# A change to a kernel

A Trainium2 kernel in raw Bass. Each change is traced through the code before it is run; then its result is given, and at the end why.

## The inputs

From the reference program:

~~~python
D_MODEL = 1024
BATCH = 1
SEQ = 1024
DEPTH = 1
CONV_CH = D_MODEL
CONV_WIDTH = 31
HEAD_DIM = 128
HEADS_PER_GROUP = 4
ATTN_GROUPS = ((128, 1), (512, 4), (2048, 16))
N_GROUPS = len(ATTN_GROUPS)
N_ATTN_HEADS = HEADS_PER_GROUP * N_GROUPS
ATTN_WIDTH = N_ATTN_HEADS * HEAD_DIM
ATTN_OUT_WIDTH = HEADS_PER_GROUP * HEAD_DIM
BLOCK = 128
D_FF = 2816
EPS = 1e-6
IN_WIDTH = 2 * CONV_CH + 3 * ATTN_WIDTH + 2 * D_MODEL
kernel_name = "hybrid_conformer_dilated_attn_block"
_drawn_inputs = setup_inputs
def setup_inputs(seed: int = 0) -> dict:
    key = jax.random.key(seed)
    ks = jax.random.split(key, 24)
    def w(k, shape, fan_in):
        return jax.random.normal(k, shape, jnp.float32) * (fan_in ** -0.5)
    def gain(k, shape):
        return 1.0 + 0.02 * jax.random.normal(k, shape, jnp.float32)
    def small(k, shape):
        return 0.02 * jax.random.normal(k, shape, jnp.float32)
    Lr = DEPTH
    return {
        "x": jax.random.normal(ks[0], (BATCH, SEQ, D_MODEL), jnp.float32),
        "ffn1_norm": gain(ks[1], (Lr, D_MODEL)),
        "ffn1_w_gate": w(ks[2], (Lr, D_MODEL, D_FF), D_MODEL),
        "ffn1_w_up": w(ks[3], (Lr, D_MODEL, D_FF), D_MODEL),
        "ffn1_w_down": w(ks[4], (Lr, D_FF, D_MODEL), D_FF),
        "mix_norm": gain(ks[5], (Lr, D_MODEL)),
        "w_in": w(ks[6], (Lr, D_MODEL, IN_WIDTH), D_MODEL),
        "conv_dw_kernel": w(ks[7], (Lr, CONV_WIDTH, CONV_CH), CONV_WIDTH),
        "conv_dw_bias": small(ks[8], (Lr, CONV_CH)),
        "conv_ln_gain": gain(ks[9], (Lr, CONV_CH)),
        "conv_ln_bias": small(ks[10], (Lr, CONV_CH)),
        "conv_w_out": w(ks[11], (Lr, CONV_CH, D_MODEL), CONV_CH),
        "attn_w_out": w(ks[12], (Lr, ATTN_OUT_WIDTH, D_MODEL), ATTN_OUT_WIDTH),
        "w_o": w(ks[13], (Lr, D_MODEL, D_MODEL), D_MODEL),
        "ffn2_norm": gain(ks[14], (Lr, D_MODEL)),
        "ffn2_w_gate": w(ks[15], (Lr, D_MODEL, D_FF), D_MODEL),
        "ffn2_w_up": w(ks[16], (Lr, D_MODEL, D_FF), D_MODEL),
        "ffn2_w_down": w(ks[17], (Lr, D_FF, D_MODEL), D_FF),
        "final_norm": gain(ks[18], (D_MODEL,)),
    }
def setup_inputs(seed=0):
    import zlib
    import numpy as np
    out = dict(_drawn_inputs(seed))
    spreads = {}
    factors = {'ffn1_norm': 6.014,
     'mix_norm': 6.257,
     'conv_dw_bias': 34.26,
     'conv_ln_gain': 172.755,
     'conv_ln_bias': 177.68,
     'ffn2_norm': 28.902,
     'final_norm': 24.284}
    for name, (base, spread) in spreads.items():
        noise = np.random.default_rng([zlib.crc32(name.encode()), seed]).standard_normal(out[name].shape)
        drawn = base * np.exp(spread * noise) if base else spread * noise
        out[name] = __import__('jax').numpy.asarray(drawn.astype(out[name].dtype))
    for name, factor in factors.items():
        out[name] = (out[name] * factor).astype(out[name].dtype)
    return out
~~~

## The kernel

This version passes the check below. Parts that the changes do not touch are left out, as marked.

~~~python
from contextlib import ExitStack
import numpy as np
import concourse.bass as bass
from concourse import mybir
F32 = mybir.dt.float32
F32R = mybir.dt.float32r
ALU = mybir.AluOpType
ACT = mybir.ActivationFunctionType
AXX = mybir.AxisListType.X
P = 128
SEQ = 1024
D_MODEL = 1024
KT = D_MODEL // P
HALF = 512
D_FF = 2816
CHUNKS = D_FF // (2 * P)
TAPS = 31
PAD = TAPS - 1
ZROW = PAD + SEQ
SLOTS = 4
GROUPS = 3
DILATION = (1, 4, 16)
SCALE = float(P) ** -0.5
EPS = 1e-6
MASKED = 1e30
NBLK = SEQ // P
PAIRS = NBLK // 2
FFN_SLABS = 6 * CHUNKS
A_SLABS = 2 * KT
B_UNITS = 22
SLAB_A = FFN_SLABS
SLAB_B = SLAB_A + A_SLABS
SLAB_C = SLAB_B + 2 * B_UNITS
SLAB_D = SLAB_C + KT
SLAB_E = SLAB_D + 4
SLAB_F = SLAB_E + KT
SLAB_G = SLAB_F + KT
N_SLABS = SLAB_G + FFN_SLABS
V_NORM1, V_MIX, V_NORM2, V_FINAL, V_LNG, V_LNB, V_DWB = range(0, 56, 8)
V_TAPS = 56
N_VEC = V_TAPS + KT * TAPS
C_IDENT, C_MEAN = 0, P
N_CONST = 2 * P
N_SLOPES = SLOTS * GROUPS
N_DIST = 512 + 256
def build_block(nc, w_slabs, x_in, vecs, consts, slopes_in, dists, out):
    x_kept = nc.dram_tensor("x_kept", (KT, P, SEQ), F32, kind="Internal").ap()
    o_kept = nc.dram_tensor("o_kept", (SLOTS, GROUPS, P, SEQ), F32, kind="Internal").ap()
    factors_kept = nc.dram_tensor("factors_kept", (SLOTS, GROUPS, SEQ), F32, kind="Internal").ap()
    gates_kept = nc.dram_tensor("gates_kept", (2 * KT, P, SEQ), F32, kind="Internal").ap()
    with ExitStack() as ctx:
        def alloc(name, shape, dt=F32, scope=ctx):
            return scope.enter_context(nc.sbuf_tensor(name, shape, dt))
        def sem(name):
            return ctx.enter_context(nc.semaphore(name))
        raw = alloc("raw", [P, 2, 1024])
        w_hi = [alloc(f"w_hi{i}", [P, 1024], F32R) for i in range(2)]
        w_lo = [alloc(f"w_lo{i}", [P, 1024], F32R) for i in range(2)]
# ... lines 59 to 61 left out
        acc = alloc("acc", [P, SEQ])
        gbuf = alloc("gbuf", [P, 2, HALF])
        hid = alloc("hid", [P, 2, HALF])
        vec = alloc("vec", [P, N_VEC])
        const = alloc("const", [P, N_CONST])
# ... lines 67 to 70 left out
        with ExitStack() as mixer:
            zbuf = alloc("zbuf", [P, KT + 1, ZROW], scope=mixer)
            slopes = alloc("slopes", [P, N_SLOPES], scope=mixer)
            m_stat = alloc("m_stat", [P, SLOTS, GROUPS, NBLK], scope=mixer)
            d_stat = alloc("d_stat", [P, SLOTS, GROUPS, NBLK], scope=mixer)
            with ExitStack() as attention:
                dist = alloc("dist", [P, N_DIST], scope=attention)
# ... lines 78 to 85 left out
            with ExitStack() as ahead:
                o_ahead = []
                for name in ("a_hi", "a_lo"):
                    alloc(f"slots_0_1_of_{name}", [P, 2, SEQ], scope=ahead)
                    o_ahead.append(alloc(f"o_under_{name}", [P, 4, HALF], scope=ahead))
            with ExitStack() as merging:
                a_hi = alloc("a_hi", [P, SLOTS, SEQ], F32R, scope=merging)
                a_lo = alloc("a_lo", [P, SLOTS, SEQ], F32R, scope=merging)
                m_rows = alloc("m_rows", [P, GROUPS, SEQ], scope=merging)
                d_rows = alloc("d_rows", [P, GROUPS, SEQ], scope=merging)
                y_mean = alloc("y_mean", [P, SEQ], scope=merging)
        x_t = alloc("x_t", [P, KT, SEQ])
        with ExitStack() as ffn:
            f_hi = alloc("f_hi", [P, 2, SEQ], F32R, scope=ffn)
            f_lo = alloc("f_lo", [P, 2, SEQ], F32R, scope=ffn)
        with ExitStack() as mixed:
            alloc("gap", [P, KT * (ZROW - SEQ) + 16], scope=mixed)
            mx_hi = alloc("mx_hi", [P, KT, SEQ], F32R, scope=mixed)
            mx_lo = alloc("mx_lo", [P, KT, SEQ], F32R, scope=mixed)
        dist_full = dist[:, 0:512]
        dist_diag = dist[:, 512:768].rearrange("p (a k) -> p a k", a=2)
        o_after = d_rows[:, :, :].rearrange("p g (r t) -> p r g t", r=2)
        factor_back = m_rows[:, :, :].rearrange("p g (r t) -> p r g t", r=2)
        y_square = zbuf[:, KT, 0:SEQ].rearrange("p (h t) -> p h t", h=2)
        ps = ctx.enter_context(nc.psum_tensor("ps", [P, 8, HALF], F32))
        def bank(b):
            return ps[:, b, :]
        slab_loaded = [sem(f"slab_loaded{i}") for i in range(2)]
        slab_rounded, slab_split, slab_used = sem("slab_rounded"), sem("slab_split"), sem("slab_used")
        one_made = sem("one_made")
        vec_loaded, const_loaded, slopes_loaded, dist_loaded = (
            sem("vec_loaded"), sem("const_loaded"), sem("slopes_loaded"), sem("dist_loaded"))
        x_loaded = [[sem(f"x_loaded{d}_{h}") for h in range(2)] for d in range(KT)]
        x_back = [sem(f"x_back{d}") for d in range(KT)]
        x_stored = sem("x_stored")
        gate_ready, gate_scaled, gate_act, gate_weighted = (
            sem("gate_ready"), sem("gate_scaled"), sem("gate_act"), sem("gate_weighted"))
        up_ready, gated, f_rounded, f_ready = (
            sem("up_ready"), sem("gated"), sem("f_rounded"), sem("f_ready"))
        down_ready, down_added = sem("down_ready"), sem("down_added")
        prep_scaled, prep_rounded, prep_ready = sem("prep_scaled"), sem("prep_rounded"), sem("prep_ready")
        squared, square_added = sem("squared"), sem("square_added")
        mean_ready, mean_shifted, root_ready, rstd_ready = (
            sem("mean_ready"), sem("mean_shifted"), sem("root_ready"), sem("rstd_ready"))
        conv_step, ysum_added = sem("conv_step"), sem("ysum_added")
        proj_ready, proj_used = sem("proj_ready"), sem("proj_used")
        side_act = sem("side_act")
        side_stored = [sem(f"side_stored{h}") for h in range(2)]
        scores_ready, s_made, max_made, max_negated = (
            sem("scores_ready"), sem("s_made"), sem("max_made"), sem("max_negated"))
        p_ready, pt_turned, pt_ready = sem("p_ready"), sem("pt_turned"), sem("pt_ready")
        o_ready, o_saved, o_stored = sem("o_ready"), sem("o_saved"), sem("o_stored")
        v_turned, v_ready = sem("v_turned"), sem("v_ready")
        rows_turned, rows_ready, row_step, weights_ready = (
            sem("rows_turned"), sem("rows_ready"), sem("row_step"), sem("weights_ready"))
        exp_ready = sem("exp_ready")
        mean_saved = sem("mean_saved")
        ymean_ready, centred, ysquared, ysquare_added = (
            sem("ymean_ready"), sem("centred"), sem("ysquared"), sem("ysquare_added"))
        factors_stored, factor_used, merge_step = sem("factors_stored"), sem("factor_used"), sem("merge_step")
        factor_loaded = [sem(f"factor_loaded{i}") for i in range(2)]
# ... lines 147 to 151 left out
        ya_ready, ya_used = sem("ya_ready"), sem("ya_used")
        yc_ready, yc_gated, mixed_made, mx_rounded, mx_ready = (
            sem("yc_ready"), sem("yc_gated"), sem("mixed_made"), sem("mx_rounded"), sem("mx_ready"))
        wo_ready, wo_added = sem("wo_ready"), sem("wo_added")
        final_made, out_stored = sem("final_made"), sem("out_stored")
        rstd_spread = sem("rstd_spread")
        def tokens(h):
            return slice(h * HALF, (h + 1) * HALF)
        def down_tile(i):
            return 4 * (i // 8) + i % 4, i // 4 % 2
        def tile_major(i):
            return i // 2, i % 2
        def o_back(n):
            return o_ahead[n][:, 0:GROUPS] if n < 2 else o_after[:, n % 2]
        def half_major(i):
            return i % KT, i // KT
        def split_natural(ap, dil, h):
            return ap.rearrange("p (i r) -> p r i", r=dil) if dil > 1 else ap
        def split_permuted(ap, dil, h):
            if dil == 1:
                return ap[:, tokens(h)]
            n = HALF // dil
            return ap.rearrange("p (r i) -> p r i", r=dil)[:, :, h * n:(h + 1) * n]
        def pair_in_natural(ap, dil, j):
            if dil == 1:
                return ap[:, 2 * P * j:2 * P * (j + 1)]
            n = 2 * P * dil // SEQ
            v = ap.rearrange("p (i r) -> p r i", r=dil)
            return v[:, n * j:n * (j + 1), :]
        def pair_psum(ap, dil):
            n = 2 * P * dil // SEQ
            return ap.rearrange("p (r i) -> p r i", r=n) if dil > 1 else ap
        def has_prev(g, b):
            return (b > 0, b % 2 == 1, False)[g]
        def pair_span(g, j, x):
            if g == 2:
                return x.rearrange("p (a k) -> p a k", a=2)[:, :, P:2 * P]
            return x if has_prev(g, 2 * j) else x[:, P:512]
        block = ctx.enter_context(nc.Block())
        @block.sync
# ... lines 192 to 207 left out
        def _(pool):
            nc.gpsimd.memset(one[:, :], 1.0).then_inc(one_made, 1)
            pool.wait_ge(one_made, 1)
            def split(it, i):
                pool.wait_ge(slab_loaded[i], it * 16 + 16)
                nc.gpsimd.tensor_tensor(w_hi[i][:, :], raw[:, i], one[:, :].to_broadcast([P, 1024]), ALU.mult).then_inc(slab_rounded, 1)
                pool.wait_ge(slab_rounded, it * 2 + (i + 1))
                nc.gpsimd.tensor_tensor(w_lo[i][:, :], raw[:, i], w_hi[i][:, :].bitcast(F32),
                                        ALU.subtract).then_inc(slab_split, 1)
            for i in range(2):
                split(0, i)
            def split_next(it, i):
                pool.wait_ge(slab_used, it * 2 + i)
                split(it, i)
            def centre(i):
                d, h = tile_major(i)
                pool.wait_ge(mean_saved, h + 1)
                nc.gpsimd.tensor_tensor(zbuf[:, d, tokens(h)], zbuf[:, d, tokens(h)], y_mean[:, tokens(h)],
                                        ALU.subtract).then_inc(centred, 1)
            def add_ysquare(i):
                d, h = tile_major(i)
                pool.wait_ge(ysquared, i + 1)
                if d == 0:
                    nc.gpsimd.tensor_copy(acc[:, tokens(h)], y_square[:, h]).then_inc(ysquare_added, 1)
                else:
                    pool.wait_ge(ysquare_added, i - 1)
                    nc.gpsimd.tensor_tensor(acc[:, tokens(h)], acc[:, tokens(h)], y_square[:, h],
                                            ALU.add).then_inc(ysquare_added, 1)
            with pool.Fori(1, SLAB_C // 2) as it:
                for i in range(2):
                    split_next(it, i)
            sums_before = (0, 0, 2, 4, 6, 8, 11, 14, 17)
            for n in range(8):
                split_next(SLAB_C // 2 + n // 2, n % 2)
                for i in range(sums_before[n], sums_before[n + 1]):
                    if i < 16:
                        centre(i)
                    if 1 <= i <= 16:
                        add_ysquare(i - 1)
            with pool.Fori(SLAB_C // 2 + 4, N_SLABS // 2) as it:
                for i in range(2):
                    split_next(it, i)
        @block.tensor
        def _(pe):
            def products(dst, slot, cols, moving, done, opens_slab=False, before=None):
                last = len(cols) - 1
                for k, (c, (m_hi, m_lo)) in enumerate(zip(cols, moving)):
                    if before is not None:
                        before(k)
                    first = pe.matmul(dst, w_hi[slot][:, c], m_hi, start=(k == 0), stop=False)
                    if opens_slab and k == 0:
                        first.then_inc(slab_used, 1)
                    pe.matmul(dst, w_hi[slot][:, c], m_lo, start=False, stop=False)
                    end = pe.matmul(dst, w_lo[slot][:, c], m_hi, start=False, stop=(k == last))
                end.then_inc(done, 1)
            def model_products(dst, slot, h, done, a=h_hi, b=h_lo, before=None):
                products(dst, slot, [slice(k * P, (k + 1) * P) for k in range(KT)],
                         [(a[:, k, tokens(h)], b[:, k, tokens(h)]) for k in range(KT)],
                         done, opens_slab=(h == 0), before=before)
            def tiles_made(made, n, where, h):
                count = {where(i): n + i + 1 for i in range(16)}
                return lambda k: pe.wait_ge(made, count[k, h])
            def statistics(n, src_ready, banks=(6, 7), done=mean_ready):
                pe.wait_ge(const_loaded, 16)
                pe.wait_ge(src_ready, n)
                for h in range(2):
                    pe.matmul(bank(banks[h]), mean_ones, acc[:, tokens(h)],
                              start=True, stop=True).then_inc(done, 1)
            def gated_chunk(c, slab, free, after_two=None, making=None):
                for f in range(2):
                    for w, done in enumerate((gate_ready, up_ready)):
                        for h in range(2):
                            if h == 0:
                                pe.wait_ge(slab_split, slab + (2 * f + w + 1))
                            free(4 * f + 2 * w + h)
                            model_products(bank(4 * f + 2 * w + h), w, h, done,
                                           before=making(h) if making and f + w == 0 else None)
                    if f == 0 and after_two is not None:
                        after_two()
# ... lines 287 to 302 left out
            def first_free(sem_before, count, b, n):
                if b >= 6:
                    pe.wait_ge(mean_shifted, 2 * n + b - 5)
                elif sem_before is not None:
                    pe.wait_ge(sem_before, count + b)
# ... lines 308 to 311 left out
            def first_statistics(sem_before, count, n):
                pe.wait_ge(sem_before, count)
                statistics(n, square_added)
# ... lines 315 to 321 left out
            def proj_half(b, u, h):
                hu = 2 * u + h
                if h == 0:
                    pe.wait_ge(slab_split, b * B_UNITS + (SLAB_B + u + 1))
                if hu > 3:
                    pe.wait_ge(proj_used, b * 44 + (hu - 3))
                else:
                    pe.wait_ge(gate_scaled if hu < 2 else gated, 4 * (CHUNKS + 3) + hu % 2 + 1)
                if hu == 3:
                    pe.wait_ge(proj_used, b * 43 + 1)
                model_products(bank(hu % 4), u % 2, h, proj_ready)
            def attend(b, m, p):
# ... lines 334 to 358 left out
                if p < PAIRS:
                    pe.wait_ge(proj_used, b * 44 + (6 * m + 4))
                    if 4 * m + p:
                        pe.wait_ge(s_made, a4 + p)
# ... lines 363 to 370 left out
                if p < 2:
                    pe.wait_ge(proj_used, b * 44 + (6 * m + 6))
                    if 2 * m + p:
                        pe.wait_ge(v_ready, a2 + p)
# ... lines 375 to 378 left out
            with pe.Fori(0, 2) as b:
                for hu in range(2 * B_UNITS):
# ... lines 381 to 384 left out
                    if 6 <= hu < 42:
                        attend(b, hu // 6 - 1, hu % 6)
                pe.wait_ge(proj_used, b * 44 + 43)
            def stat_rows(i):
                src = (m_stat, d_stat)[i // 3]
                if i == 1:
                    pe.wait_ge(mean_saved, 2)
                if i > 1:
                    pe.wait_ge(rows_ready, i - 1)
                for blk in range(NBLK):
                    last = pe.transpose(ps[0:SLOTS, 4 + i % 2 * 2 + blk // 4, (blk % 4) * P:(blk % 4 + 1) * P],
                                        src[:, :, i % 3, blk], ident)
                last.then_inc(rows_turned, 1)
            for hu in range(2 * KT):
                if hu % 2 == 0:
                    pe.wait_ge(slab_split, SLAB_C + hu // 2 + 1)
                if hu < 4:
                    pe.wait_ge(proj_used, 88 + hu - 3)
                elif hu < 6:
                    pe.wait_ge(rows_ready, 5)
                else:
                    pe.wait_ge(proj_used, 88 + hu - 5)
                model_products(bank(hu % 6), hu // 2 % 2, hu % 2, proj_ready)
                if hu == 0:
                    pe.wait_ge(o_saved, 48)
                    statistics(KT + 1, ysum_added, (6, 7), ymean_ready)
                    stat_rows(0)
                if hu == 1:
                    stat_rows(1)
                    stat_rows(2)
                if hu == 2:
                    stat_rows(3)
                    stat_rows(4)
                    stat_rows(5)
                if hu == 15:
                    pe.wait_ge(rows_ready, 6)
                    statistics(16, ysquare_added)
            pe.wait_ge(slab_split, SLAB_D + 1)
            for k in range(SLOTS):
                for i in range(4):
                    d, h = tile_major(i)
                    c = slice(k * 256 + d * P, k * 256 + (d + 1) * P)
                    if k == 0:
                        pe.wait_ge(proj_used, 101 + i)
                    if d == 0:
                        pe.wait_ge(a_ready, 2 * k + h + 1)
                    first = pe.matmul(bank(i), w_hi[0][:, c], a_hi[:, k, tokens(h)], start=(k == 0), stop=False)
                    if k == 0 and i == 0:
                        first.then_inc(slab_used, 1)
                    pe.matmul(bank(i), w_hi[0][:, c], a_lo[:, k, tokens(h)], start=False, stop=False)
                    end = pe.matmul(bank(i), w_lo[0][:, c], a_hi[:, k, tokens(h)], start=False,
                                    stop=(k == SLOTS - 1))
                    if k == SLOTS - 1:
                        end.then_inc(ya_ready, 1)
            for i in range(4, 16):
                d, h = tile_major(i)
                if i % 4 == 0:
                    pe.wait_ge(slab_split, SLAB_D + i // 4 + 1)
                if i < 6:
                    pe.wait_ge(proj_used, 95 + i)
                elif i < 8:
                    pe.wait_ge(mean_shifted, 6)
                else:
                    pe.wait_ge(ya_used, i - 7)
                products(bank(i % 8), i // 4 % 2,
                         [slice(k * 256 + (d % 2) * P, k * 256 + (d % 2 + 1) * P) for k in range(SLOTS)],
                         [(a_hi[:, k, tokens(h)], a_lo[:, k, tokens(h)]) for k in range(SLOTS)],
                         ya_ready, opens_slab=(i % 4 == 0))
            for i in range(16):
                if i % 2 == 0:
                    pe.wait_ge(slab_split, SLAB_E + i // 2 + 1)
                if i < 8:
                    pe.wait_ge(ya_used, i + 9)
                else:
                    pe.wait_ge(yc_gated, i - 7)
                model_products(bank(i % 8), i // 2 % 2, i % 2, yc_ready,
                               before=tiles_made(norm_ready, 0, tile_major, i) if i < 2 else None)
            for i in range(16):
                if i % 2 == 0:
                    pe.wait_ge(slab_split, SLAB_F + i // 2 + 1)
                if i < 8:
                    pe.wait_ge(yc_gated, i + 9)
                else:
                    pe.wait_ge(wo_added, i - 7)
                model_products(bank(i % 8), i // 2 % 2, i % 2, wo_ready, mx_hi, mx_lo,
                               before=tiles_made(mx_ready, 0, tile_major, i) if i < 2 else None)
            ffn_chunk(CHUNKS + 4, CHUNKS, SLAB_G, lambda b: first_free(wo_added, 9, b, 3),
                      lambda: first_statistics(wo_added, 16, 48),
                      lambda h: tiles_made(prep_ready, 32, tile_major, h))
            with pe.Fori(CHUNKS + 1, 2 * CHUNKS) as c:
                ffn_chunk(c + 4, c, c * 6 + (SLAB_G - 6 * CHUNKS),
                          lambda b: pe.wait_ge(down_added, c * 16 + (b - 7)))
            pe.wait_ge(down_added, 32 * CHUNKS)
            pe.wait_ge(square_added, 64)
            for blk in range(NBLK):
                last = pe.matmul(ps[:, 6, blk:blk + 1], acc[:, blk * P:(blk + 1) * P], mean_ones[:, 0:1],
                                 start=True, stop=True)
            last.then_inc(mean_ready, 1)
            pe.wait_ge(rstd_ready, 9)
            for blk in range(NBLK):
                last = pe.matmul(ps[:, blk // 4, (blk % 4) * P:(blk % 4 + 1) * P],
                                 tok_rstd[:, blk:blk + 1].to_broadcast([P, P]), ident, start=True, stop=True)
                if blk % 4 == 3:
                    last.then_inc(rstd_spread, 1)
        @block.scalar
        def _(act):
            act.dma_start(vec[:, :], vecs).then_inc(vec_loaded, 16)
            for d in range(KT):
                act.dma_start(x_t[:, d, tokens(0)], x_in[d][:, tokens(0)]).then_inc(x_loaded[d][0], 16)
            def prep(n, where, squares=False):
                for i in range(16):
                    d, h = where(i)
                    act.wait_ge(prep_scaled, 16 * n + i + 1)
                    nc.scalar.activation(h_hi[:, d, tokens(h)], hid[:, i % 2], ACT.Copy).then_inc(prep_rounded, 1)
                    if n == 1 and h == 1:
                        act.dma_start(x_kept[d], x_t[:, d]).then_inc(x_stored, 16)
                    if squares:
                        square(n, i, where)
            def square(n, i, where):
                d, h = where(i)
                if i >= 2:
                    act.wait_ge(square_added, 16 * n + i - 1)
                nc.scalar.activation(gbuf[:, i % 2], x_t[:, d, tokens(h)], ACT.Square).then_inc(squared, 1)
            def squares(n, where):
                for i in range(16):
                    square(n, i, where)
            def root(n, dst=rstd):
                for h in range(2):
                    act.wait_ge(mean_shifted, 2 * n + h + 1)
                    nc.scalar.activation(dst[:, tokens(h)], dst[:, tokens(h)], ACT.Sqrt).then_inc(root_ready, 1)
            def gate(c, f, func):
                for h in range(2):
                    act.wait_ge(gate_scaled, c * 4 + (2 * f + h + 1))
                    nc.scalar.activation(gbuf[:, h], gbuf[:, h], func).then_inc(gate_act, 1)
            def ffn_chunk(c):
                for f in range(2):
                    gate(c, f, ACT.Silu)
                    for h in range(2):
                        act.wait_ge(gated, c * 4 + (2 * f + h + 1))
                        nc.scalar.activation(f_hi[:, f, tokens(h)], hid[:, h], ACT.Copy).then_inc(f_rounded, 1)
            prep(0, half_major)
            squares(0, half_major)
# ... lines 527 to 539 left out
            def side_gate(n, tile, h):
                nc.scalar.activation(gbuf[:, h], gbuf[:, h], ACT.Sigmoid).then_inc(side_act, 1)
                act.wait_ge(side_act, n)
                act.dma_start(gates_kept[tile][:, tokens(h)], gbuf[:, h]).then_inc(side_stored[h], 16)
            def attend(b, m, p):
                g = m % GROUPS
# ... lines 546 to 574 left out
            with act.Fori(0, 2) as b:
                for hu in range(6, 2 * B_UNITS):
                    if hu >= 36:
                        i = hu - 36
                        act.wait_ge(proj_used, b * 44 + (hu + 1))
                        side_gate(b * 8 + (i + 1), b * 4 + i // 2, i % 2)
                    if hu < 42:
                        attend(b, hu // 6 - 1, hu % 6)
                act.wait_ge(o_stored, b * 96 + 96)
            def side(i):
                act.wait_ge(proj_used, 89 + i)
                side_gate(17 + i, KT + i // 2, i % 2)
            def rows(i):
                dst, dil = (m_rows, d_rows)[i // 3][0:SLOTS, i % 3, :], DILATION[i % 3]
                act.wait_ge(rows_turned, i + 1)
                for h in range(2):
                    src = ps[0:SLOTS, 4 + i % 2 * 2 + h, :]
                    if dil == 1:
                        view = dst[:, tokens(h)]
                    else:
                        view = dst.rearrange("p (i r) -> p r i", r=dil)[:, h * dil // 2:(h + 1) * dil // 2, :]
                        src = src.rearrange("p (r i) -> p r i", r=dil // 2)
                    last = nc.scalar.activation(view, src, ACT.Copy)
                last.then_inc(rows_ready, 1)
            def ysquare(i):
                d, h = tile_major(i)
                act.wait_ge(centred, i + 1)
                if i >= 2:
                    act.wait_ge(ysquare_added, i - 1)
                nc.scalar.activation(y_square[:, h], zbuf[:, d, tokens(h)], ACT.Square).then_inc(ysquared, 1)
            def ysquares(first, end):
                for i in range(first, end):
                    ysquare(i)
            def merge(n):
                s, h = tile_major(n)
                act.wait_ge(merged, n + 1)
                nc.scalar.activation(a_hi[:, s, tokens(h)], o_back(n)[:, 0], ACT.Copy).then_inc(a_rounded, 1)
            def load_o(n):
                s, h = tile_major(n)
                act.dma_start(o_back(n), o_kept[s].rearrange("g e t -> e g t")[:, :, tokens(h)])\
                   .then_inc(o_back_loaded[n % 4], 16)
            def load_factors(n):
                s, h = tile_major(n)
                act.dma_start(factor_back[:, n % 2],
                              factors_kept[s:s + 1, :, tokens(h)].to_broadcast([P, GROUPS, HALF]))\
                   .then_inc(factor_loaded[n % 2], 16)
            side(0)
            for h in range(2):
                act.wait_ge(ymean_ready, h + 1)
                nc.scalar.activation(y_mean[:, tokens(h)], bank(6 + h), ACT.Copy).then_inc(mean_saved, 1)
            rows(0)
            side(1)
# ... lines 627 to 639 left out
            ysquares(3, 4)
            act.wait_ge(o_stored, 16 * SLOTS * GROUPS)
            load_o(0)
            load_o(1)
            side(4)
            ysquares(4, 6)
            act.wait_ge(weights_ready, 3)
            act.dma_start(factors_kept, m_rows[0:SLOTS, :, :]).then_inc(factors_stored, 16)
            side(5)
            act.wait_ge(factors_stored, 16)
# ... lines 650 to 670 left out
            def load_gate(n):
                if n >= 2:
                    act.wait_ge(ya_used if n < 18 else yc_gated, n - 1 if n < 18 else n - 17)
                tile, h = tile_major(n)
                act.dma_start(gbuf[:, n % 2], gates_kept[(tile + KT) % (2 * KT)][:, tokens(h)])\
                   .then_inc(gate_back[n % 2], 16)
# ... lines 677 to 680 left out
            for i in range(16):
# ... lines 682 to 685 left out
                act.wait_ge(norm_act, i + 1)
                nc.scalar.activation(h_hi[:, d, tokens(h)], hid[:, i % 2], ACT.Copy).then_inc(norm_rounded, 1)
                if i >= 1:
                    load_gate(i + 1)
            load_gate(17)
            for i in range(16):
                d, h = tile_major(i)
                act.wait_ge(mixed_made, i + 1)
                nc.scalar.activation(mx_hi[:, d, tokens(h)], hid[:, i % 2], ACT.Copy).then_inc(mx_rounded, 1)
                if i + 2 < 16:
                    load_gate(18 + i)
# ... lines 697 to 710 left out
        def _(dve):
            v = nc.vector
            def prep_scale(n, i, gain, where):
                d, h = where(i)
                if i >= 2:
                    dve.wait_ge(prep_ready, 16 * n + i - 1)
                v.tensor_scalar(hid[:, i % 2], x_t[:, d, tokens(h)], vec[:, gain + d:gain + d + 1], None,
                                ALU.mult).then_inc(prep_scaled, 1)
            def prep_rest(n, i, where):
                d, h = where(i)
                dve.wait_ge(prep_rounded, 16 * n + i + 1)
                v.tensor_tensor(h_lo[:, d, tokens(h)], hid[:, i % 2], h_hi[:, d, tokens(h)].bitcast(F32),
                                ALU.subtract).then_inc(prep_ready, 1)
            def add_square(n, i, where):
                d, h = where(i)
                dve.wait_ge(squared, 16 * n + i + 1)
                if d == 0:
                    v.tensor_copy(acc[:, tokens(h)], gbuf[:, i % 2]).then_inc(square_added, 1)
                else:
                    before = max(k for k in range(i) if where(k)[1] == h)
                    dve.wait_ge(square_added, 16 * n + before + 1)
                    v.tensor_tensor(acc[:, tokens(h)], acc[:, tokens(h)], gbuf[:, i % 2],
                                    ALU.add).then_inc(square_added, 1)
            def inverse_root(n, m, dst=rstd):
                for h in range(2):
                    dve.wait_ge(mean_ready, 2 * n + h + 1)
                    v.tensor_scalar(dst[:, tokens(h)], bank(6 + h), EPS, None, ALU.add).then_inc(mean_shifted, 1)
                for h in range(2):
                    dve.wait_ge(root_ready, m + h + 1)
                    v.reciprocal(dst[:, tokens(h)], dst[:, tokens(h)]).then_inc(rstd_ready, 1)
                dve.wait_ge(rstd_ready, 2 * n + 2)
            def gate(c, f, first=False):
                for h in range(2):
                    dve.wait_ge(gate_ready, c * 4 + (2 * f + h + 1))
                    if f == 1 or not first:
                        dve.wait_ge(gated, c * 4 + (2 * f + h - 1))
                    v.tensor_tensor(gbuf[:, h], bank(4 * f + h), rstd[:, tokens(h)], ALU.mult)\
                     .then_inc(gate_scaled, 1)
                    dve.wait_ge(gate_act, c * 4 + (2 * f + h + 1))
                    v.tensor_tensor(gbuf[:, h], gbuf[:, h], rstd[:, tokens(h)], ALU.mult)\
                     .then_inc(gate_weighted, 1)
            def up(c, f, h, dst):
                dve.wait_ge(up_ready, c * 4 + (2 * f + h + 1))
                dve.wait_ge(gate_weighted, c * 4 + (2 * f + h + 1))
                v.tensor_tensor(dst, bank(4 * f + 2 + h), gbuf[:, h], ALU.mult).then_inc(gated, 1)
            def ffn_gates(c, cf, first=False):
                for f in range(2):
                    gate(c, f, first)
                    for h in range(2):
                        if f == 1:
                            dve.wait_ge(f_ready, cf * 4 + (h + 1))
                        up(c, f, h, hid[:, h])
                        dve.wait_ge(f_rounded, cf * 4 + (2 * f + h + 1))
                        v.tensor_tensor(f_lo[:, f, tokens(h)], hid[:, h], f_hi[:, f, tokens(h)].bitcast(F32),
                                        ALU.subtract).then_inc(f_ready, 1)
            def add_down(cd, i):
                d, h = down_tile(i)
                dve.wait_ge(down_ready, cd * 16 + (i + 1))
                v.scalar_tensor_tensor(x_t[:, d, tokens(h)], bank(i % 8), 0.5, x_t[:, d, tokens(h)],
                                       ALU.mult, ALU.add).then_inc(down_added, 1)
            dve.wait_ge(vec_loaded, 16)
            for i in range(17):
# ... lines 773 to 799 left out
            dve.wait_ge(x_stored, 16 * KT)
            v.memset(zbuf[:, :, 0:PAD], 0.0).then_inc(conv_step, 1)
            v.memset(acc[:, :], 0.0).then_inc(ysum_added, 1)
            def conv_taps(tile, first, end):
                y = zbuf[:, tile, 0:SEQ]
                for t in range(first, end):
# ... lines 806 to 811 left out
                    else:
                        dve.wait_ge(conv_step, tile * TAPS + (t + 1))
                        v.scalar_tensor_tensor(y, z, k, y, ALU.mult, ALU.add).then_inc(conv_step, 1)
                if end == TAPS:
                    dve.wait_ge(conv_step, tile * TAPS + (TAPS + 1))
# ... lines 817 to 830 left out
            def take_proj(b, u, h):
                m, kind = u // 3, u % 3
                dil = DILATION[m % GROUPS]
                dst = (q_t[:, m % 2, :], k_t[:, m % 2, :], v_t[:, :])[kind]
                dve.wait_ge(proj_ready, b * 44 + (2 * u + h + 1))
                v.tensor_tensor(split_permuted(dst, dil, h), split_natural(bank((2 * u + h) % 4), dil, h),
                                split_natural(rstd[:, tokens(h)], dil, h), ALU.mult).then_inc(proj_used, 1)
            def take_gate(b, u, h, n, src):
                dve.wait_ge(proj_ready, b * 44 + (2 * u + h + 1))
                if n is not None:
                    dve.wait_ge(side_stored[h], n)
                v.tensor_tensor(gbuf[:, h], src, rstd[:, tokens(h)], ALU.mult).then_inc(proj_used, 1)
            def soften(b, m, p):
                g = m % GROUPS
# ... lines 845 to 848 left out
                v.scalar_tensor_tensor(pair_span(g, p, dst), d, slopes[:, bass.ds(slot * GROUPS + g, 1)],
                                       pair_span(g, p, ps[:, 4, :]), ALU.mult, ALU.add).then_inc(s_made, 1)
                dve.wait_ge(s_made, a4 + (p + 1))
                peaks = m_stat[:, slot, g, 2 * p:2 * p + 2]
# ... lines 853 to 858 left out
                dve.wait_ge(max_made, a4 * 2 + (2 * p + 2))
                v.tensor_scalar(neg_max[:, p % 2, :], peaks, -SCALE, None, ALU.mult).then_inc(max_negated, 1)
            dve.wait_ge(slopes_loaded, 16)
            dve.wait_ge(dist_loaded, 16)
# ... lines 863 to 878 left out
            def side(i):
                take_gate(2, i // 2, i % 2, 128 + 16 * (i // 2), bank(i % 6))
# ... lines 881 to 884 left out
            d_g = [d_rows[0:SLOTS, g, :] for g in range(GROUPS)]
            dve.wait_ge(rows_ready, 3)
            v.tensor_tensor(top, m_g[0], m_g[1], ALU.max).then_inc(row_step, 1)
            dve.wait_ge(row_step, 1)
# ... lines 889 to 892 left out
            side(2)
            dve.wait_ge(rows_ready, 6)
            for g in range(GROUPS):
                dve.wait_ge(exp_ready, g + 1)
                v.tensor_tensor(d_g[g], d_g[g], m_g[g], ALU.mult).then_inc(row_step, 1)
            side(3)
            side(4)
# ... lines 900 to 906 left out
            for g in range(GROUPS):
                v.tensor_tensor(m_g[g], m_g[g], d_g[0], ALU.mult).then_inc(weights_ready, 1)
            for i in range(5, 8):
                side(i)
            def merge(n):
# ... lines 912 to 915 left out
                for g in range(GROUPS):
                    v.tensor_tensor(o[g], o[g], factor_back[:, n % 2, g], ALU.mult).then_inc(factor_used, 1)
                dve.wait_ge(factor_used, GROUPS * n + 2)
                v.tensor_tensor(o[0], o[0], o[1], ALU.add).then_inc(merge_step, 1)
# ... lines 920 to 922 left out
                dve.wait_ge(a_rounded, n + 1)
                v.tensor_tensor(a_lo[:, s, tokens(h)], o[0], a_hi[:, s, tokens(h)].bitcast(F32),
                                ALU.subtract).then_inc(a_ready, 1)
            for n in range(8):
                merge(n)
                side(8 + n)
                if n == 6:
                    for h in range(2):
                        dve.wait_ge(mean_ready, 4 + h + 1)
                        v.tensor_scalar(acc[:, tokens(h)], bank(6 + h), EPS, None, ALU.add).then_inc(mean_shifted, 1)
            for h in range(2):
                dve.wait_ge(root_ready, 4 + h + 1)
                v.reciprocal(acc[:, tokens(h)], acc[:, tokens(h)]).then_inc(rstd_ready, 1)
            dve.wait_ge(rstd_ready, 6)
            for i in range(17):
                if i < 16:
                    d, h = tile_major(i)
                    if i >= 2:
                        dve.wait_ge(norm_ready, i - 1)
                    v.scalar_tensor_tensor(hid[:, i % 2], zbuf[:, d, tokens(h)], vec[:, V_LNG + d:V_LNG + d + 1],
                                           acc[:, tokens(h)], ALU.mult, ALU.mult).then_inc(norm_made, 1)
                if i >= 1:
                    d, h = tile_major(i - 1)
                    dve.wait_ge(norm_rounded, i)
                    v.tensor_tensor(h_lo[:, d, tokens(h)], hid[:, (i - 1) % 2], h_hi[:, d, tokens(h)].bitcast(F32),
                                    ALU.subtract).then_inc(norm_ready, 1)
                    dve.wait_ge(ya_ready, i)
                    dve.wait_ge(gate_back[(i - 1) % 2], 16 * ((i - 1) // 2 + 1))
                    v.tensor_tensor(zbuf[:, d, tokens(h)], bank((i - 1) % 8), gbuf[:, (i - 1) % 2],
                                    ALU.mult).then_inc(ya_used, 1)
            for i in range(17):
                if i < 16:
                    d, h = tile_major(i)
                    dve.wait_ge(yc_ready, i + 1)
                    dve.wait_ge(gate_back[i % 2], 16 * (8 + i // 2 + 1))
                    dve.wait_ge(mx_ready if i >= 2 else norm_ready, i - 1 if i >= 2 else 16)
                    v.tensor_tensor(hid[:, i % 2], bank(i % 8), gbuf[:, i % 2], ALU.mult).then_inc(yc_gated, 1)
                    dve.wait_ge(yc_gated, i + 1)
                    dve.wait_ge(ya_used, i + 1)
                    v.tensor_tensor(hid[:, i % 2], hid[:, i % 2], zbuf[:, d, tokens(h)], ALU.add)\
                     .then_inc(mixed_made, 1)
                if i >= 1:
                    d, h = tile_major(i - 1)
                    dve.wait_ge(mx_rounded, i)
                    v.tensor_tensor(mx_lo[:, d, tokens(h)], hid[:, (i - 1) % 2], mx_hi[:, d, tokens(h)].bitcast(F32),
                                    ALU.subtract).then_inc(mx_ready, 1)
            for i in range(17):
                if i < 16:
                    d, h = tile_major(i)
                    dve.wait_ge(wo_ready, i + 1)
                    dve.wait_ge(x_back[d], 16)
                    v.tensor_tensor(x_t[:, d, tokens(h)], bank(i % 8), x_t[:, d, tokens(h)], ALU.add)\
                     .then_inc(wo_added, 1)
                    dve.wait_ge(wo_added, i + 1)
                    prep_scale(2, i, V_NORM2, tile_major)
                if i >= 1:
                    prep_rest(2, i - 1, tile_major)
                    add_square(2, i - 1, tile_major)
            inverse_root(3, 6)
            ffn_gates(CHUNKS + 4, CHUNKS)
            for i in range(16):
                add_down(CHUNKS, i)
            with dve.Fori(CHUNKS + 1, 2 * CHUNKS - 1) as c:
                ffn_gates(c + 4, c)
# ... lines 987 to 998 left out
            for i in range(16):
                d, h = half_major(i)
                dve.wait_ge(rstd_spread, h + 1)
                v.scalar_tensor_tensor(x_t[:, d, tokens(h)], x_t[:, d, tokens(h)], vec[:, V_FINAL + d:V_FINAL + d + 1],
                                       bank(h), ALU.mult, ALU.mult).then_inc(final_made, 1)
def _shape_constants():
    consts = np.zeros((P, N_CONST), np.float32)
    consts[:, C_IDENT:C_IDENT + P] = np.eye(P)
    consts[:, C_MEAN:C_MEAN + P] = 1.0 / D_MODEL
    slope_cols = np.zeros((P, N_SLOPES), np.float32)
    heads = np.arange(1, SLOTS * GROUPS + 1, dtype=np.float32)
    slopes = np.power(np.float32(2.0), -8.0 * heads / np.float32(SLOTS * GROUPS))
    for s in range(SLOTS):
        for g in range(GROUPS):
            slope_cols[:, s * GROUPS + g] = -slopes[g * SLOTS + s] * DILATION[g] / SCALE
# ... lines 1014 to 1020 left out
    return consts, slope_cols, dists
def _columns(w, first):
    return w[:, first:first + P].reshape(KT, P, P).transpose(1, 0, 2).reshape(P, 1024)
def _ffn_slabs(gate, up, down):
    for c in range(CHUNKS):
        for f in range(2):
            yield _columns(gate, (2 * c + f) * P)
            yield _columns(up, (2 * c + f) * P)
        rows = down[2 * c * P:2 * (c + 1) * P].reshape(2, P, 2, HALF)
        for j in range(2):
            yield rows[:, :, j].transpose(1, 0, 2).reshape(P, 1024)
# ... lines 1032 to 1057 left out
def kernel(**inputs):
# ... lines 1059 to 1075 left out
    args = [nc.dram_tensor(n, a.shape, F32, kind="ExternalInput").ap() for n, a in arrays.items()]
    out = nc.dram_tensor("out_t", (KT, P, SEQ), F32, kind="ExternalOutput").ap()
# ... lines 1078 to 1081 left out
~~~

## The check

Each version is built for the chip and then run in the instruction-level simulator with its race detector on. The run must end, and the outputs must be finite and agree with the reference within bounds. A version can fail by a data race, a semaphore race, a deadlock, NaN or inf, wrong values, a read of memory that it has not written, or a refusal by the build. The simulator fills memory that was never written with NaN and refuses most reads of bytes that still belong to an earlier tile.

## Change 1, to the kernel above

~~~diff
--- before.py
+++ after.py
@@ -236,7 +236,7 @@
             with pool.Fori(1, SLAB_C // 2) as it:
                 for i in range(2):
                     split_next(it, i)
-            sums_before = (0, 0, 2, 4, 6, 8, 11, 14, 17)
+            sums_before = (0, 0, 2, 5, 7, 8, 10, 12, 17)
             for n in range(8):
                 split_next(SLAB_C // 2 + n // 2, n % 2)
                 for i in range(sums_before[n], sums_before[n + 1]):
@@ -416,9 +416,6 @@
                     stat_rows(3)
                     stat_rows(4)
                     stat_rows(5)
-                if hu == 15:
-                    pe.wait_ge(rows_ready, 6)
-                    statistics(16, ysquare_added)
             pe.wait_ge(slab_split, SLAB_D + 1)
             for k in range(SLOTS):
                 for i in range(4):
@@ -436,6 +433,9 @@
                                     stop=(k == SLOTS - 1))
                     if k == SLOTS - 1:
                         end.then_inc(ya_ready, 1)
+                if k == 1:
+                    pe.wait_ge(rows_ready, 6)
+                    statistics(16, ysquare_added)
             for i in range(4, 16):
                 d, h = tile_major(i)
                 if i % 4 == 0:
~~~

### Trace

1. The diff, in order.
 - Pool: `sums_before` becomes (0,0,2,5,7,8,10,12,17). It regroups `centre` and `add_ysquare` between slab splits (zbuf, acc, y_square; `centred`, `ysquare_added`, `slab_used`).
 - PE: the `hu == 15` wait on `rows_ready` 6 and `statistics(16, ysquare_added)` are removed (banks 6 and 7, acc, `mean_ready`).
 - PE: the same two lines return inside `for k in range(SLOTS)`, after the four `i` of `k == 1`, while groups are open in banks 0 to 3.

2. Constants. CHUNKS = 11, FFN_SLABS = 66, SLAB_B = 82, SLAB_C = 126, SLAB_D = 134. `split_next(63 + n // 2, n % 2)` waits `slab_used` >= 126 + n and fills slab 126 + n. The table still runs from 0 to 17, so centres 0..15 and adds 0..15 each occur once.

3. Does the pool now ask for squares before ACT can make them? At n = 2 it takes i = 2,3,4, so `add_ysquare(3)` needs `ysquared` 4. ACT's `ysquares(3, 4)` precedes `side(4)`. Slab 128, covering hu 4 and 5, is already split by then. At n = 3, i = 5,6 needs `ysquared` 6; `ysquares(4, 6)` follows only `side(4)`, which needs hu = 4. At n = 4 the last add is 6, as before. At n = 5 and 6 the last adds are 8 and 10, against 9 and 12 formerly. No earlier demand for a later slab appears in the printed lines.

4. Do later centres hold ACT up? Centres 12 and 13 move to n = 7, behind `slab_used` >= 133, the opening of hu = 12. That needs `proj_used` 88+12-5 = 95, DVE `side(6)`, whose store dependency is ACT `side(4)`, printed before `ysquares(4, 6)`. ACT lines 650-670 are left out, so their exact order stays unread; the printed dependencies form no cycle here.

5. Does the moved statistics disturb the open groups? Banks 0..3 hold the sums; `statistics` writes banks 6 and 7 with `start=True`. The Trainium skill's PSUM page confines that clearing to the written bank and quadrants, so banks 0..3 keep their bits. Banks 6 and 7 are protected from the row transposes by the retained `rows_ready` 6, and products i = 6,7 still wait `mean_shifted` 6.

6. Who consumes the statistics? DVE runs:
 `for n in range(8): merge(n); side(8 + n)`, and `if n == 6:` it executes `dve.wait_ge(mean_ready, 4 + h + 1)`. The first threshold is 5. Earlier `mean_ready` statistics at indices 0 and 1 give 4 increments; the y-mean call uses `ymean_ready`. Index 3 later waits for 7, which agrees. Value 5 can therefore come only from the moved call.

7. What must PE pass before that call? At k = 0 each i executes `pe.wait_ge(proj_used, 101 + i)`: thresholds 101, 102, 103, 104. The two B passes contribute 88, since PE waits `88 + hu - 5` afterwards and ACT `side(i)` waits `89 + i`. Each DVE `side(i)` adds one through `take_gate`. Thus side(0) yields 89, side(12) 101, side(13) 102, side(14) 103 and side(15) 104.

8. Which DVE trip issues side(15)? n = 0 issues side(8), n = 4 issues side(12), n = 6 issues side(14), and n = 7 issues side(15). The `mean_ready` wait stands after side(14) in trip n = 6. When DVE reaches it, `proj_used` is 103.

9. Run the join. PE finishes hu = 15, whose own wait is only 98, and passes slab 134's split. For k = 0, i = 0,1,2 pass at 101, 102, 103. At i = 3 PE needs 104. DVE cannot issue side(15) until `mean_ready` reaches 5, and PE cannot issue statistics until k = 0 and k = 1 finish. Formerly the call sat after hu = 15 and before the 104 wait, so the loop was open; now it closes.

10. Can anything else break it? The `a_ready` waits at k = 1 need at most 4, from merges 0..3, so they are not the obstacle. Left-out lines of `merge` cannot supply side(15), as the count of 104 includes exactly sixteen sides. ACT raises neither semaphore in its printed paths.

11. Weighing: the pool regrouping closes on printed waits and the PSUM move is bank-disjoint. The PE–DVE cycle, `proj_used` 104 against `mean_ready` 5, is met on every schedule before any output is formed. The forecast is a deadlock.

Verdict before the run: it deadlocks (chance of passing: 3 in 100).

### Result

The version deadlocked.

~~~text
DeadlockException: Deadlock detected!
simulate(): machine quiescent with 39 timeline(s) still parked — deadlock:
  core 0 I-10654: parked on SemWait { wait: SyncWait { sync_type: semaphore, id: 150, ant_name: Some("mean_ready"), wait_mode: sem_ge_imm, wait_value: Some(5), wait_reg: None }, receive_overhead_ns: 7 }
  core 0 I-11498: parked on SemWait { wait: SyncWait { sync_type: semaphore, id: 103, ant_name: Some("slab_split"), wait_mode: sem_ge_reg, wait_value: None, wait_reg: Some("SP_tmp_70") }, receive_overhead_ns: 0 }
  core 0 I-11503: parked on SemWait { wait: SyncWait { sync_type: semaphore, id: 104, ant_name: Some("slab_used"), wait_mode: sem_ge_reg, wait_value: None, wait_reg: Some("Pool_tmp_283") }, receive_overhead_ns: 8 }
  core 0 I-3727: parked on SemWait { wait: SyncWait { sync_type: semaphore, id: 157, ant_name: Some("proj_used"), wait_mode: sem_ge_imm, wait_value: Some(104), wait_reg: None }, receive_overhead_ns: 29 }
[cut]
~~~

## Trying a fix

Step 9 of the trace found this fault: I-3727 is PE parked on proj_used 104 before i = 3 of k = 0, I-10654 is DVE parked on mean_ready 5 in trip n = 6. The moved statistics must come after the wait for 103 and before 104. That PE point leaves DVE and ACT order alone.

~~~diff
--- before.py
+++ after.py
@@ -434,7 +434,7 @@
                     if k == SLOTS - 1:
                         end.then_inc(ya_ready, 1)
-                if k == 1:
-                    pe.wait_ge(rows_ready, 6)
-                    statistics(16, ysquare_added)
+                    if k == 0 and i == 2:
+                        pe.wait_ge(rows_ready, 6)
+                        statistics(16, ysquare_added)
             for i in range(4, 16):
                 d, h = tile_major(i)
~~~

PE now needs only proj_used 103, given by side(14), before it raises mean_ready to 5 and 6; DVE then reaches side(15) and gives 104. Banks 6 and 7 stay apart from the open groups in banks 0 to 2. The statistics need ysquare_added 16, which the pool reaches before slab 134 is split, a split PE already awaits. The risk left is the regrouped pool against the left-out ACT lines, which looks small. Chance of passing: 90 in 100.

The patched version passed the check.

The run confirms that the cycle is gone; it was not run on a chip. The patch cures the fault and keeps the call in the `SLOTS` loop, but gives up having the fourth product and all of `k == 1` ahead of it. "must come after the wait for 103" is false: any point before the wait for 104 opens this cycle. "needs only proj_used 103" leaves out `rows_ready` 6, `ysquare_added` 16 and other waits. No run tested the pool hunk alone.

## Why change 1 failed

The rule comes from the code: a wait needs an increment that does not itself lie behind that wait. Before the change, `statistics(16, ysquare_added)` stood after hu = 15 and before `proj_used` 101 to 104 were asked for, so DVE could pass trip n = 6 and reach side(15).

The semaphore waits are the program's own, so a chip would also hang (not run); the Trainium skill's page Debugging Trainium Hangs names unsatisfiable semaphore waits as a cause.

The trace in hindsight. The forecast was right, and steps 7 to 9 decided it. Step 3 has one false phrase: "`ysquares(4, 6)` follows only `side(4)`". The printed ACT lines also put the `o_stored` wait, `load_o(0)` and `load_o(1)` before it. That wait asks for 192, which the second B pass already reached, so nothing changes. Steps 3 and 4 touch ACT lines partly left out. Step 6 relied on partly unprinted callers for the first four `mean_ready` increments, and the park on 5 agrees with it. The pool table is unchanged in the patched version, which passed; that settles those doubts for the simulator.

To carry over. When work that one engine waits for moves, on another engine, past waits on the first engine's progress, compare the highest count those waits ask for with the count the first engine can reach before it waits for that work. Here these are 104 and 103.
